# A change to a kernel

A Trainium2 kernel in raw Bass for eight cores. Each change is traced through the code before it is run; then its result is given, and at the end why.

## The inputs

From the reference program:

~~~python
D_MODEL = 1024
BATCH = 2
SEQ = 16384
DEPTH = 4
DEC_BATCH = 8
DEC_SEQ = 32
PAST_LEN = 4096
CHUNK = 64
D_MIX = D_MODEL
D_A = D_MIX // 2
N_A_HEADS = 4
A_HEAD_DIM = D_A // N_A_HEADS
GMLP_CHUNK = 128
D_B = D_MIX // 4
POOL_WINDOWS = (2, 4, 8, 16)
N_POOL_GROUPS = len(POOL_WINDOWS)
POOL_GROUP = D_B // N_POOL_GROUPS
POOL_HIST = max(POOL_WINDOWS) - 1
D_C = D_MIX - D_A - D_B
CONV_W = 3
CONV_HIST = CONV_W - 1
D_IN = 2 * D_A + D_B + 3 * D_C
D_FF = 11 * D_MODEL // 4
EPS = 1e-6
kernel_name = 'hybrid_stream_gmlp_pool_shortconv'
def setup_inputs(seed: int = 0) -> dict:
    key = jax.random.key(seed)
    ks = jax.random.split(key, 24)
    f32 = jnp.float32
    nrm = lambda k, s, sc: jax.random.normal(k, s, f32) * sc
    return {
        'x_prompt': nrm(ks[0], (BATCH, SEQ, D_MODEL), 1.0),
        'x_sample': nrm(ks[1], (DEC_BATCH, DEC_SEQ, D_MODEL), 1.0),
        'state_pool': nrm(ks[2], (DEPTH, DEC_BATCH, POOL_HIST, D_B), 1.0),
        'state_conv': nrm(ks[3], (DEPTH, DEC_BATCH, CONV_HIST, D_C), 1.0),
        'state_ffn_conv': nrm(ks[4], (DEPTH, DEC_BATCH, CONV_HIST, 2 * D_FF), 1.0),
        'norm1_g': 1.0 + nrm(ks[5], (DEPTH, D_MODEL), 0.02),
        'w_in': nrm(ks[6], (DEPTH, D_MODEL, D_IN), D_MODEL ** -0.5),
        'w_s': nrm(ks[7], (DEPTH, N_A_HEADS, GMLP_CHUNK, GMLP_CHUNK), 0.5 * GMLP_CHUNK ** -0.5),
        'b_s': 1.0 + nrm(ks[8], (DEPTH, N_A_HEADS, GMLP_CHUNK), 0.1),
        'w_pool': nrm(ks[9], (DEPTH, N_POOL_GROUPS, POOL_GROUP, POOL_GROUP), POOL_GROUP ** -0.5),
        'pool_scale': 1.0 + nrm(ks[10], (DEPTH, D_B), 0.1),
        'w_conv': nrm(ks[11], (DEPTH, CONV_W, D_C), CONV_W ** -0.5),
        'w_out': nrm(ks[12], (DEPTH, D_MIX, D_MODEL), D_MIX ** -0.5),
        'norm2_g': 1.0 + nrm(ks[13], (DEPTH, D_MODEL), 0.02),
        'w_up': nrm(ks[14], (DEPTH, D_MODEL, 2 * D_FF), D_MODEL ** -0.5),
        'w_fconv': nrm(ks[15], (DEPTH, CONV_W, 2 * D_FF), CONV_W ** -0.5),
        'b_fconv': nrm(ks[16], (DEPTH, 2 * D_FF), 0.02),
        'w_down': nrm(ks[17], (DEPTH, D_FF, D_MODEL), D_FF ** -0.5),
        'final_g': 1.0 + nrm(ks[18], (D_MODEL,), 0.02),
    }
~~~

## The kernel

This version passes the check below. Parts that the changes do not touch are left out, as marked.

~~~python
import numpy as np
import concourse.bass as bass
import concourse.mybir as mybir
from concourse.bass_utils import run_bass_kernel_spmd
F32 = mybir.dt.float32
BF16 = mybir.dt.bfloat16
ALU = mybir.AluOpType
AF = mybir.ActivationFunctionType
D = 1024
KC = 8
DEPTH = 4
DFF = 2816
NJ = 22
NCH = 44
EPS = 1e-6
SAMP = 32
MAIN = 4096
SHIFT = 18
HALO = 384
GAP = 2
PX = 14
NTOK = HALO + MAIN + SHIFT
NOUT = MAIN + SHIFT
TAIL0 = HALO + MAIN
NSLOT = 8
SLOT = KC * 256
SQW = 484
NF = 3
FW = 484
LC = SHIFT + GAP + SAMP
BSW = 128 + LC
O_G1 = 0
O_G2 = O_G1 + DEPTH * KC
O_FG = O_G2 + DEPTH * KC
O_PSC = O_FG + KC
O_WCV = O_PSC + DEPTH * 2
O_WF = O_WCV + DEPTH * 2 * 3
O_BF = O_WF + DEPTH * NCH * 3
O_INVW = O_BF + DEPTH * NCH
O_INVC = O_INVW + 2
O_FLAG = O_INVC + 32
O_EPS = O_FLAG + 1
O_M01 = O_EPS + 1
NCST = O_M01 + 2
class Sched:
    def __init__(self):
        self.progs = {e: [] for e in ("pe", "act", "dve", "pool", "sp")}
        self.count = {}
        self.waited = {e: {} for e in self.progs}
        self.res_w = {}
        self.res_r = {}
        self.cur_phase = {}
        self.prev_phase = {}
    def add_sem(self, name):
        self.count[name] = 0
    def phase_switch(self):
        for s, v in self.cur_phase.items():
            if self.prev_phase.get(s, 0) < v:
                self.prev_phase[s] = v
        self.cur_phase = {}
    def op(self, eng, fn, reads=(), writes=(), sem=None, inc=1, region=False):
        deps = {}
        def add(tok):
            if tok is None:
                return
            s, v = tok
            if deps.get(s, 0) < v:
                deps[s] = v
        for r in reads:
            add(self.res_w.get(r))
        for w in writes:
            add(self.res_w.get(w))
            for s, v in self.res_r.get(w, {}).items():
                add((s, v))
        if region:
            for s, v in self.prev_phase.items():
                add((s, v))
        prog = self.progs[eng]
        waited = self.waited[eng]
        for s, v in deps.items():
            if s == eng == "pe":
                continue
            if waited.get(s, 0) < v:
                waited[s] = v
                prog.append(("wait", s, v))
        semname = sem or eng
        self.count[semname] += inc
        tok = (semname, self.count[semname])
        prog.append(("op", fn, semname, inc))
        for r in reads:
            d = self.res_r.setdefault(r, {})
            if d.get(tok[0], 0) < tok[1]:
                d[tok[0]] = tok[1]
        for w in writes:
            self.res_w[w] = tok
            self.res_r[w] = {}
        if region:
            if self.cur_phase.get(tok[0], 0) < tok[1]:
                self.cur_phase[tok[0]] = tok[1]
        return tok
    def wait_all(self, eng, semnames):
        prog = self.progs[eng]
        for s in semnames:
            v = self.count[s]
            if v > 0 and self.waited[eng].get(s, 0) < v:
                self.waited[eng][s] = v
                prog.append(("wait", s, v))
class Tile:
    def __init__(self, idx, tok0, T, cut, last, out=None):
        self.idx = idx
        self.tok0 = tok0
        self.T = T
        if out is None:
            self.V = self.F = self.Q = self.M = self.D = (0,) * DEPTH
        else:
            self.D = out
            self.V = tuple((max(d - 2, 0) // 128) * 128 for d in out[:-1]) + (out[-1],)
            self.F = tuple(max(d - 18, v) for d, v in zip(out, self.V))
            self.Q = tuple(max(d - 4, v) for d, v in zip(out, self.V))
            self.M = tuple(max(d - 2, v) for d, v in zip(out, self.V))
        self.base = min(self.F) // 32 * 32
        self.cut = cut
        self.first = idx == 0
        self.last = last
        self.nreal = T - (GAP + SAMP if last else 0)
        self.px = PX if last else 0
        self.xn = "x%d" % (idx % 2)
    def units(self, start):
        return [(0, start, self.cut), (1, self.cut, self.T)]
    def nranges(self, l, ui):
        c0, c1 = (self.V[l], self.cut) if ui == 0 else (self.cut, self.T)
        if c1 - c0 <= 512:
            return [(c0, c1)]
        return [(96, c1), (c0, 96)]
def make_tiles():
    ts = [Tile(0, 0, 1024, 608, False, out=(128, 256, 384, 384))]
    for i in range(1, 4):
        ts.append(Tile(i, 1024 + 896 * (i - 1), 896, 448, False))
    t0 = 1024 + 896 * 3
    ts.append(Tile(4, t0, NTOK - t0 + GAP + SAMP, 416, True))
    return ts
class Cols:
    def __init__(self, ap, at):
        self.ap = ap
        self.at = at
    def __getitem__(self, ix):
        c, b = ix[-1], self.at[0]
        return self.ap[ix[:-1] + (slice(c.start - b, c.stop - b),)]
TILES = make_tiles()
def blks(name, c0, c1):
    return ["%s.%d" % (name, b) for b in range(c0 // 32, (c1 + 31) // 32)]
def kblks(name, ks, c0, c1):
    out = []
    for k in ks:
        out += blks("%s.%d" % (name, k), c0, c1)
    return out
ALLK = range(KC)
def build():
    nc = bass.Bass("TRN2", target_bir_lowering=False)
    tiles = TILES
    TMAX = max(t.T for t in tiles)
    TW = max(t.T - t.base for t in tiles)
    T1 = max(t.T for t in tiles if t.idx % 2 == 1)
    NCHK = (TMAX + 127) // 128
    def din(name, shape):
        return nc.dram_tensor(name, list(shape), F32, kind="ExternalInput").ap()
    def dout(name, shape):
        return nc.dram_tensor(name, list(shape), F32, kind="ExternalOutput").ap()
    xT = din("xT", [128, KC, NTOK + GAP + SAMP])
# ... lines 170 to 190 left out
    def sb(name, shape, dt):
        return nc.alloc_sbuf_tensor(name, list(shape), dt)
    cst = sb("cst_t", [128, NCST], F32)
# ... lines 194 to 197 left out
    ones_b = sb("ones_b", [128, 128], BF16)
# ... lines 199 to 201 left out
    ycat_t = sb("m_yc", [128, KC, TW], BF16)
# ... lines 203 to 211 left out
    class Carver:
        def __init__(self):
            self.t = None
            self.off = 0
            self.top = 0
        def skip(self, shape, dt):
            esz = 4 if dt == F32 else 2
            self.off = (self.off + 31) // 32 * 32
            o = self.off
            self.off += int(np.prod(shape[1:])) * esz
            self.top = max(self.top, self.off)
            return (o, shape, dt)
        def view(self, spec):
            o, shape, dt = spec
            n = int(np.prod(shape[1:]))
            if dt == F32:
                ap = self.t[:, o // 4:o // 4 + n]
            else:
                ap = self.t[:].bitcast(BF16)[:, o // 2:o // 2 + n]
            if len(shape) == 3:
                ap = ap.rearrange("p (a b) -> p a b", a=shape[1])
            return ap
    cv = Carver()
    T = TW
# ... lines 236 to 245 left out
    cv.off = 0
# ... lines 247 to 249 left out
    cv.t = sb("union", [128, ub // 4], F32)
    u_b, vt, P, A1, A2, acc, Q, d_b = [cv.view(s) for s in (s_u, s_vt, s_P, s_A1, s_A2, s_acc, s_Q, s_d)]
    hid_t = cv.view(s_hid)
    at = [0]
    u_b, P, A1, A2, acc, Q, d_b, hid, ycat = [Cols(b_, at) for b_ in (u_b, P, A1, A2, acc, Q, d_b, hid_t, ycat_t)]
# ... lines 255 to 260 left out
    def ix(n, dt=F32):
        o = ioff[0]
        ioff[0] += n if dt == F32 else (n + 1) // 2
        assert ioff[0] <= KC * T1
        return xflat[:, o:o + n] if dt == F32 else xflat[:, o:ioff[0]].bitcast(BF16)[:, 0:n]
# ... lines 266 to 269 left out
    bsf = ix(DEPTH * BSW)
    bsh = ix(DEPTH * BSW, BF16)
    bsr = ix(DEPTH * BSW)
    sffn = ix(DEPTH * NCH * 2).rearrange("p (a b) -> p a b", b=2)
    ftmp = ix(DEPTH * NCH).rearrange("p (a b) -> p a b", b=1)
    dum = sb("dum", [128, 1], F32)
    accb = sb("accb", [128, 3, SQW], BF16)
    vf = ycf[0:LC, KC * TW // 2 - 512:KC * TW // 2]
    ps = nc.alloc_psum_tensor("ps", [128, 8, 512], F32)
    sem_names = ["pe", "act", "dve", "pool", "cst", "ia", "ib", "ic", "id", "ie", "if", "ig", "ih", "wp", "xld0_0", "xld0_1", "xldi", "xld1_0", "xld1_1", "misc", "vst"] + \
        ["ring%d" % i for i in range(NSLOT)] + ["st%d" % i for i in range(4)]
    def C(off, n=1):
        return cst[:, off:off + n]
    def emit(wseq):
        S = Sched()
        for n_ in sem_names:
            S.add_sem(n_)
        noted = []
        st = {"bank": 0, "fs": 0, "wc": 0, "wi": 0, "stc": 0, "ab": 0, "sq": 0, "t": 0.0, "in": False, "lim": 3}
        def next_bank():
            b = st["bank"] % 8
            st["bank"] += 1
            return b
        released = {}
        deferred = []
        def pump():
            if wseq is None:
                return
            while st["wi"] < len(wseq):
                i = st["wi"]
                if (i >= NSLOT and not released.get(i - NSLOT)) or i >= st["wc"] + st["lim"]:
                    return
                st["wi"] += 1
                slot = i % NSLOT
                dst, src = ring[:, slot, :], wseq[i]
                S.op("pool", lambda e, dst=dst, src=src: e.dma_start(out=dst, in_=src),
                     writes=["ring%d" % slot], sem="ring%d" % slot, inc=16)
        def wget(src):
            i = st["wc"]
            st["wc"] += 1
            noted.append(src)
            pump()
            assert wseq is None or st["wi"] > i
            return i, "ring%d" % (i % NSLOT), ring[:, i % NSLOT, :]
        def wrel(w):
            released[w[0]] = True
            pump()
        def later(dt, fn):
            deferred.append((st["t"] + dt, fn))
            deferred.sort(key=lambda d_: d_[0])
        def run_deferred(upto):
            if st["in"]:
                return
            st["in"] = True
            while deferred and deferred[0][0] <= upto:
                deferred.pop(0)[1]()
            st["in"] = False
        def ensure():
            run_deferred(float("inf"))
        def mm(mms, reads, writes, region=False):
            run_deferred(st["t"])
            st["t"] += sum(float(np.prod(m_[0].shape[1:])) for m_ in mms) / 2400.0
            def fn(e, mms=mms):
                ins = None
                for (o, l_, r, sta, sto) in mms:
                    ins = e.matmul(o, l_, r, start=sta, stop=sto)
                return ins
            return S.op("pe", fn, reads=reads, writes=writes, region=region)
        def act(out, in_, func, reads, writes, region=False, **kw):
            S.op("act", lambda e: e.activation(out=out, in_=in_, func=func, **kw), reads=reads, writes=writes,
                 region=region)
        def stt(out, in0, scalar, in1, op0, op1, reads, writes, region=False):
            S.op("dve", lambda e: e.scalar_tensor_tensor(out=out, in0=in0, scalar=scalar, in1=in1, op0=op0, op1=op1),
                 reads=reads, writes=writes, region=region)
        def tt(eng, out, in0, in1, op, reads, writes, region=False):
            S.op(eng, lambda e: e.tensor_tensor(out=out, in0=in0, in1=in1, op=op), reads=reads, writes=writes,
                 region=region)
        def dma(out, in_, sem, reads=(), writes=(), region=False):
            S.op("sp", lambda e: e.dma_start(out=out, in_=in_), reads=reads, writes=writes, sem=sem, inc=16,
                 region=region)
        X1 = kblks("x1", ALLK, 0, T1)
        def early():
            for t_, nm in ((phist, "ph"), (qhist, "qh"), (hhist, "hh")):
                S.op("dve", lambda e, t_=t_: e.memset(t_[:], 0.0), writes=["%s%d" % (nm, l) for l in range(DEPTH)])
            S.op("dve", lambda e: e.memset(ones_b[:], 1.0), writes=["ones"])
            dma(cst[:], cst_d, "cst", writes=["cst"])
        def early2():
            for i, (dst, src, nm) in enumerate([
                    (wsTf, wsT_d, "i.ws"), (maskt, mask_d, "i.mk"), (wsCf[0:LC], wsC_d, "i.wc"),
                    (maskC[0:LC], maskC_d, "i.mc"), (bsf, bs2_d, "i.bs"), (sffn, sffn_d, "i.sf"),
                    (pso[:, :, 1, :, :], spool_d, "spool"), (qso[:, :, 1, :, :], sconv_d, "sconv")]):
                dma(dst, src, "i" + "abcdefgh"[i], writes=[nm])
            S.op("pool", lambda e: e.dma_start(out=wpool[:], in_=wpool_d), writes=["wpool"], sem="wp", inc=16)
        def prep():
            nm = DEPTH * 4
            tt("dve", wsT[:], wsTf, maskt.rearrange("p (a b) -> p a b", a=1).broadcast_to([128, nm, 128]), ALU.mult,
               ["i.ws", "i.mk"] + X1, ["wsT"])
            tt("dve", wsC[:], wsCf[0:LC], maskC[0:LC].rearrange("p (a b) -> p a b", a=1).broadcast_to([LC, nm, LC]),
               ALU.mult, ["i.wc", "i.mc"] + X1, ["wsC"])
            S.op("dve", lambda e: e.tensor_copy(out=bsh, in_=bsf), reads=["i.bs"] + X1, writes=["bs_h"])
            S.op("dve", lambda e: e.tensor_copy(out=bsr, in_=bsh), reads=["bs_h"] + X1, writes=["bs_r"])
            tt("dve", bsr, bsf, bsr, ALU.subtract, ["bs_r", "i.bs"] + X1, ["bs_r"])
            S.op("dve", lambda e: e.tensor_scalar(out=bsf, in0=bsh, scalar1=C(O_M01), scalar2=None, op0=ALU.mult),
                 reads=["bs_h", "bs_r"] + X1, writes=["i.bs"])
            stt(bs2[:], bsr, C(O_M01 + 1), bsf, ALU.mult, ALU.add, ["i.bs", "bs_r"] + X1, ["bs2"])
            wf = cst[:, O_WF:O_WF + DEPTH * NCH * 3].rearrange("p (c t) -> p c t", t=3)
            nn = DEPTH * NCH
            tt("dve", fix[:], sffn, wf[:, :, 0:1].broadcast_to([128, nn, 2]), ALU.mult, ["i.sf"] + X1, ["fix"])
            tt("dve", ftmp, sffn[:, :, 1:2], wf[:, :, 1:2], ALU.mult, ["i.sf"] + X1, ["ftmp"])
            tt("dve", fix[:, :, 0:1], fix[:, :, 0:1], ftmp, ALU.add, ["fix", "ftmp"] + X1, ["fixa"])
        def xap(t):
            return xbuf[t.idx % 2]
        class Norm:
            def __init__(self, t, c0, c1, goff, scr, ai, final=None):
                self.t, self.c0, self.c1, self.goff, self.final = t, c0, c1, goff, final
                self.scr, self.ai = scr, ai
                self.n = c1 - c0
                self.k = 0
            def buf(self, i):
                if self.scr == "u":
                    return nq[i][:, 0:self.n], ["nq%d" % i], True
                return yq[i][:, 0:self.n], ["yq%d" % i], False
            def sq(self):
                assert self.n <= SQW
                t, c0, c1, k, n = self.t, self.c0, self.c1, self.k, self.n
                self.k += 1
                x = xap(t)
                xb = blks("%s.%d" % (t.xn, k), c0, c1)
                aap, anm, reg = self.buf(self.ai)
                if k == 0:
                    act(aap, x[:, k, c0:c1], AF.Square, xb, anm, region=reg)
                    return
                st["sq"] += 1
                si = (2 + st["sq"] % 4) if self.scr == "u" else (3 + st["sq"] % 4)
                sap, snm, reg = self.buf(si)
                act(sap, x[:, k, c0:c1], AF.Square, xb, snm, region=reg)
                if k < KC - 1:
                    tt("pool", aap, aap, sap, ALU.add, anm + snm, anm, region=reg)
                else:
                    self.bi = st["ab"] % 3
                    st["ab"] += 1
                    tt("pool", accb[:, self.bi, 0:n], aap, sap, ALU.add, anm + snm, ["accb%d" % self.bi], region=reg)
            def end(self, b=None, step=0):
                c0, c1, n = self.c0, self.c1, self.n
                if b is None:
                    b = next_bank()
                    mm([(ps[:, b, 0:n], ones_b[:], accb[:, self.bi, 0:n], True, True)],
                       ["accb%d" % self.bi, "ones"], ["ps%d" % b])
                rs = blks("rs", c0, c1)
                r = rstd[:, c0:c1]
                act(r, ps[:, b, 0:n], AF.Ln, ["ps%d" % b, "cst"], rs, bias=C(O_EPS), scale=1.0 / D)
                act(r, r, AF.Exp, rs, rs, scale=-0.5)
                for i, p in enumerate(range(0, KC, 2)):
                    if step:
                        later(i * step, lambda p=p: self.scale(p, p + 2))
                    else:
                        self.scale(p, p + 2)
            def scale(self, ka, kb):
                t, c0, c1 = self.t, self.c0, self.c1
                x, rs = xap(t), blks("rs", c0, c1)
                for k in range(ka, kb):
# ... lines 431 to 434 left out
                    else:
                        stt(x[:, k, c0:c1], x[:, k, c0:c1], C(self.goff + k), rstd[:, c0:c1], ALU.mult, ALU.mult,
                            xb + rs, xb)
                        self.final(k)
                if self.final is None and t.last and c1 == t.T and kb == KC:
                    s0 = t.T - SAMP
                    S.op("dve", lambda e: e.memset(h[:, :, s0:s0 + 2], 0.0), writes=kblks("h", ALLK, s0 - 2, s0))
            def direct(self, row, off):
                t, c0, c1, n = self.t, self.c0, self.c1, self.n
                x = xap(t)
                b = next_bank()
                nm = ["dsq%d.%d" % (k, c0) for k in range(KC)]
                for k in range(KC):
                    xb = blks("%s.%d" % (t.xn, k), c0, c1)
                    if k % 2 == 0:
                        act(hid_t[:, row + k, off:off + n], x[:, k, c0:c1], AF.Square, xb, [nm[k]], region=True)
                    else:
                        tt("dve", hid_t[:, row + k, off:off + n], x[:, k, c0:c1], x[:, k, c0:c1], ALU.mult, xb, [nm[k]], region=True)
                mm([(ps[:, b, 0:n], ones_b[:], hid_t[:, row + k, off:off + n], k == 0, k == KC - 1) for k in range(KC)],
                   nm + ["ones"], ["ps%d" % b], region=True)
                return b
        def out_proj(t, units, order, wk, src, srcname, ks, na, nb, side=None, done=None, hold=False, region=False):
            x = xap(t)
            norms = (na, nb)
            left = [KC, KC]
            for g, (m, gi) in enumerate(order):
                ui, c0, c1 = units[gi]
                n = c1 - c0
                ws = [wk(m, k) for k in ks]
                b = next_bank()
                lst = [(ps[:, b, 0:n], ws[i][1], src[:, k, c0:c1], i == 0, i == len(ks) - 1) for i, k in enumerate(ks)]
                rns = sorted(set(w_[0] for w_ in ws))
                cuts = [0, 4, 6, 7, 8] if m == 0 and len(ks) == KC else [0, len(ks)]
                for i, j in zip(cuts, cuts[1:]):
                    mm(lst[i:j], rns + kblks(srcname, ks[i:j], c0, c1), ["ps%d" % b], region=region)
                xb = blks("%s.%d" % (t.xn, m), c0, c1)
                tt("dve", x[:, m, c0:c1], ps[:, b, 0:n], x[:, m, c0:c1], ALU.add, ["ps%d" % b] + xb, xb)
                norms[gi].sq()
                left[gi] -= 1
                if left[gi] == 0:
                    if done is not None:
                        done(gi)
                    if not (hold and gi == 0):
                        later(2.6, norms[gi].end)
                if side is not None:
                    side(g, m, gi)
        def mixer(t, l):
            T, F, Q0, M = t.T, t.F[l], t.Q[l], t.M[l]
            s0 = T - SAMP
            R = dict(region=True)
# ... lines 485 to 489 left out
            def hr(c0, c1):
                return kblks("h", ALLK, c0, c1)
            def fm_mm(rn_, wv, c0, c1, cuts=(0, KC)):
                n = c1 - c0
                b = next_bank()
                for i, j in zip(cuts, cuts[1:]):
                    mm([(ps[:, b, 0:n], wv[:, k, :], h[:, k, 2 + c0:2 + c1], k == 0, k == KC - 1) for k in range(i, j)],
                       [rn_] + kblks("h", range(i, j), c0, c1), ["ps%d" % b])
                return b, n
# ... lines 499 to 506 left out
            chunks = [(a, min(128, T - a)) for a in range(t.V[l], T, 128)]
            def v_chunk(t0, L):
                ci = t0 // 128
                b = next_bank()
                mm([(ps[0:L, b, :], h[:, k, 2 + t0:2 + t0 + L], vw[k // 4][:, k % 4, :], k == 0, k == KC - 1)
                    for k in range(KC)], [v_[1] for v_ in vsl] + hr(t0, t0 + L), ["ps%d" % b])
                act(vt[0:L, ci, :], ps[0:L, b, :], AF.Copy, ["ps%d" % b], ["vt%d" % ci], **R)
                if t.last and L < 128:
                    vfn = kblks("yc", (6, 7), 0, TMAX)
                    act(vf[0:L, :], ps[0:L, b, :], AF.Copy, ["ps%d" % b], vfn)
                    dma(o_v[:, l, :], vf[L - SAMP:L, :], "vst", reads=vfn, writes=["vst"])
            for gi, (ui, c0, c1) in enumerate(units):
                if gi == 1:
                    for c_ in chunks:
                        if c_[0] + c_[1] <= c0:
                            v_chunk(*c_)
                    ensure()
                    if t.first and l == 0:
                        S.wait_all("sp", ["pe"])
                        early2()
                for s_ in range(3):
                    for j in range(2):
                        rn_, wv = fw[3 * s_ + j]
# ... lines 530 to 568 left out
            W = 16 + T + t.px
# ... lines 570 to 577 left out
                e0 = TAIL0 - t.tok0
                act(pso[:, l, 0, :, :], P[:, :, e0:e0 + 16], AF.Copy, allP, ["spool"], **R)
                act(pso[:, l, 1, :, :], P[:, :, T + PX:T + PX + 16], AF.Copy, allP, ["spool"], **R)
            if t.first and l == 0:
                prep()
            for c_ in chunks:
                if c_[0] + c_[1] > units[0][2]:
                    v_chunk(*c_)
            for v_ in vsl:
# ... lines 587 to 617 left out
            nb = Norm(t, units[1][1], units[1][2], O_G2 + l * KC, "u", 1)
            def wk(m, k):
                w = wo[m // 2]
                return w[1], w[2].rearrange("p (t k m) -> p t k m", t=2, k=KC)[:, m % 2, k, :]
            for gi, (ui, q0, q1) in enumerate(units):
# ... lines 623 to 663 left out
                for hd in range(4):
# ... lines 665 to 667 left out
                    for pi, (cs, a, e_) in enumerate(pieces):
                        ci = cs // 128
                        lastp = pi == len(pieces) - 1
                        if cs + 128 > T:
                            L = T - cs
# ... lines 673 to 679 left out
                    tt("dve", ycat[:, hd, q0:q1], ps[:, b, 0:tot], u_b[:, hd, q0:q1], ALU.mult,
                       ["ps%d" % b] + blks("u%d" % hd, q0, q1), blks("yc.%d" % hd, q0, q1), **R)
                for j in range(2):
                    b = next_bank()
                    n = q1 - q0
                    mm([(ps[:, b, 0:n], wpool[:, l * 2 + j, :], d_b[:, j, q0:q1], True, True)],
                       ["d%d0" % j, "d%d1" % j, "wpool"], ["ps%d" % b], region=True)
                    act(ycat[:, 4 + j, q0:q1], ps[:, b, 0:n], AF.Identity, ["ps%d" % b], blks("yc.%d" % (4 + j), q0, q1),
                        scale=C(O_PSC + l * 2 + j))
                for j in range(2):
                    b, n = fm_mm(wgb[1], wgv[:, j, :, :], q0, q1)
                    tt("dve", ycat[:, 6 + j, q0:q1], ps[:, b, 0:n], acc[:, j, q0:q1], ALU.mult,
                       ["ps%d" % b] + blks("acc%d" % j, q0, q1), blks("yc.%d" % (6 + j), q0, q1), **R)
                if gi == 1:
                    wrel(wgb)
                if gi == 0:
                    wo += [wget(w_out_d[l, i]) for i in range(4)]
                def side(g, m, gi_):
                    if gi_ == 1 and m % 2 == 1:
                        wrel(wo[m // 2])
                if gi == 1:
                    na.end(step=1.5)
                out_proj(t, units, [(m, gi) for m in range(KC)], wk, ycat, "yc", range(KC), na, nb, side=side, hold=True)
        def ffn(t, l, nxt):
            units = t.units(t.D[l])
            T = t.T
            NFRONT, NBACK = 4, 2
            plan = [(j, u_) for u_ in units for j in range(NFRONT)]
            plan += [(j, u_) for j in range(NFRONT, NJ - NBACK) for u_ in units]
            plan += [(j, u_) for u_ in units for j in range(NJ - NBACK, NJ)]
            def whole_h():
                ensure()
                if not t.last:
                    act(hhist[:, l, :, :], h[:, :, T:T + 2], AF.Copy, kblks("h", ALLK, T - 2, T), ["hh%d" % l])
            upw = {}
            R = dict(region=True)
            for (j, (ui, c0, c1)) in plan:
                if j not in upw:
                    if j < NFRONT:
                        blk = list(range(NFRONT))
                    elif j >= NJ - NBACK:
                        blk = list(range(NJ - NBACK, NJ))
                    else:
                        blk = [j]
                    for jj in blk:
                        upw[jj] = wget(w_up_d[l, jj])
                rn_, wv = upw[j][1], upw[j][2].rearrange("p (k t m) -> p k t m", k=KC, t=2)
                n = c1 - c0
                banks = []
                for t_ in range(2):
# ... lines 730 to 732 left out
                    for ka, kb in zip(cuts, cuts[1:]):
                        hrd = kblks("h", range(ka, kb), max(c0 - 2, 0), c1) + (["h.hist"] if c0 == 0 else [])
                        mm([(ps[:, b, 0:n + 2], wv[:, k, t_, :], h[:, k, c0:c1 + 2], k == 0, k == KC - 1)
                            for k in range(ka, kb)], [rn_] + hrd, ["ps%d" % b])
                if j == 0 and ui == 0:
                    whole_h()
                fi = st["fs"] % NF
                st["fs"] += 1
                bufs = [fscr[t_][fi][:, 0:n] for t_ in range(2)]
                sbuf_ = fscr[2][fi][:, 0:n]
# ... lines 743 to 754 left out
                for t_ in range(2):
# ... lines 756 to 762 left out
                    if samp:
                        a0 = T - SAMP - c0
                        tt("pool", buf[:, a0:a0 + 2], buf[:, a0:a0 + 2], fix[:, l * NCH + c, :], ALU.add,
                           [rname, "fixa"], [rname], **R)
                    if t_ == 0:
                        act(sbuf_, buf, AF.Silu, [rname], ["f2.%d" % fi], **R)
                tt("pool", hid[:, j, c0:c1], sbuf_, bufs[1], ALU.mult, ["f2.%d" % fi, "f1.%d" % fi],
                   blks("hid.%d" % j, c0, c1), **R)
                if ui == 1:
                    wrel(upw[j])
            def halo_flag(gi):
                if gi:
                    return
                if t.first and l < DEPTH - 1 and t.V[l + 1] < HALO:
                    x = xap(t)
                    a0 = t.V[l + 1]
                    xs = kblks(t.xn, ALLK, a0, HALO)
                    S.op("dve", lambda e: e.tensor_scalar(out=x[:, :, a0:HALO], in0=x[:, :, a0:HALO],
                                                          scalar1=C(O_FLAG), scalar2=None, op0=ALU.mult),
                         reads=xs, writes=xs)
            NSH = 4
            order = [(m, gi) for m in range(NSH) for gi in range(2)]
            order += [(m, gi) for gi in range(2) for m in range(NSH, KC)]
            wd = {}
            gone = [0]
            def wk(m, k):
                c = NJ * m + k
                if c // 16 not in wd:
                    wd[c // 16] = wget(w_dn_d[l, c // 16])
                w = wd[c // 16]
                return w[1], w[2][:, (c % 16) * 128:(c % 16 + 1) * 128]
            xnorm = []
            act(dum[:], C(O_EPS), AF.Ln, [], ["dum"])
            def side(g, m, gi):
                if gi == 1:
                    while gone[0] < (NJ * (m + 1) // 16 if m < KC - 1 else 11):
                        wrel(wd[gone[0]])
                        gone[0] += 1
                if nxt is not None and g < 8:
                    if g % 4 == 0:
                        (a, e_), = nxt.nranges(0, g // 4)
                        xnorm.append(Norm(nxt, a, e_, O_G1, "y", 2))
                    xnorm[-1].sq()
                    xnorm[-1].sq()
                    if g % 4 == 3:
                        later(2.6, xnorm[-1].end)
            nn = []
            for gi, (ui, c0, c1) in enumerate(units):
                if l < DEPTH - 1:
                    (a, e_), = t.nranges(l + 1, gi)
# ... lines 813 to 815 left out
            out_proj(t, units, order, wk, hid, "hid", range(NJ), nn[0], nn[1], side=side, done=halo_flag, region=True)
        def finisher(t, ui, c0, c1):
            x = xap(t)
            a = max(c0, HALO if t.first else 0)
            e_ = min(c1, t.nreal)
            o0 = t.tok0 + a - HALO
            step = 2 if t.last and ui == 1 else KC
            def fin(k):
                if (k + 1) % step:
                    return
                ks = range(k + 1 - step, k + 1)
                k0, k1 = ks[0], ks[-1] + 1
                store(x[:, k0:k1, a:e_], yT_d[:, k0:k1, o0:o0 + e_ - a], kblks(t.xn, ks, a, e_))
                if t.last and ui == 1:
                    store(x[:, k0:k1, t.T - SAMP:t.T], ysT_d[:, k0:k1, :], kblks(t.xn, ks, t.T - SAMP, t.T))
            return fin
        def store(src_ap, dst_ap, reads):
            i = st["stc"] % 4
            st["stc"] += 1
            dma(dst_ap, src_ap, "st%d" % i, reads=reads, writes=["stq%d" % i])
        def load_x(t):
            x = xap(t)
            for si, (c0, c1) in enumerate([(0, t.cut), (t.cut, t.T)]):
                dma(x[:, :, c0:c1], xT[:, :, t.tok0 + c0:t.tok0 + c1], "xld%d_%d" % (t.idx % 2, si),
                    writes=kblks(t.xn, ALLK, c0, c1))
        t0 = tiles[0]
        x0 = xap(t0)
        ca = t0.cut
        dma(x0[:, 0:4, 0:ca], xT[:, 0:4, 0:ca], "xld0_0", writes=kblks(t0.xn, range(4), 0, ca))
        S.op("act", lambda e: e.dma_start(out=x0[:, 4:8, 0:ca], in_=xT[:, 4:8, 0:ca]),
             writes=kblks(t0.xn, range(4, 8), 0, ca), sem="xldi", inc=16)
        early()
        S.wait_all("pool", ["xld0_0"])
        pump()
        S.wait_all("sp", ["xld0_0"])
        dma(x0[:, :, ca:t0.T], xT[:, :, ca:t0.T], "xld0_1", writes=kblks(t0.xn, ALLK, ca, t0.T))
        n0, n1 = [Norm(t0, a, e_, O_G1, "y", 0) for (a, e_) in t0.nranges(0, 0)]
        (a, e_), = t0.nranges(0, 1)
        n2 = Norm(t0, a, e_, O_G1, "y", 1)
        n0.end(n0.direct(0, 0))
        for n_, row, off in ((n1, KC, 0), (n2, 0, n0.n)):
            b_ = n_.direct(row, off)
            later(1.4, lambda n_=n_, b_=b_: n_.end(b_))
        st["lim"] = NSLOT
        pump()
        for ti, t in enumerate(tiles):
            at[0] = t.base
            for l in range(DEPTH):
                S.phase_switch()
# ... lines 865 to 872 left out
        ensure()
        S.wait_all("sp", ["st0", "st1", "st2", "st3", "misc", "vst"])
        return S, noted
    _, wseq = emit(None)
    S, _ = emit(wseq)
    from contextlib import ExitStack
    with ExitStack() as es:
        sems = {n: es.enter_context(nc.semaphore(n)) for n in sem_names}
        block = es.enter_context(nc.Block())
        def replay(engobj, prog):
            for it in prog:
                if it[0] == "wait":
                    engobj.wait_ge(sems[it[1]], it[2])
                else:
                    ins = it[1](engobj)
                    ins.then_inc(sems[it[2]], it[3])
        @block.sync
        def _(e):
            replay(e, S.progs["sp"])
        @block.gpsimd
        def _(e):
            replay(e, S.progs["pool"])
        @block.tensor
        def _(e):
            replay(e, S.progs["pe"])
        @block.scalar
        def _(e):
            replay(e, S.progs["act"])
        @block.vector
        def _(e):
            replay(e, S.progs["dve"])
    return nc
def _fm(a):
    a = np.asarray(a, np.float32)
    n = a.shape[-1] // 128
    a = a.reshape(a.shape[:-1] + (n, 128))
    return np.ascontiguousarray(np.moveaxis(a, -1, 0))
# ... lines 910 to 940 left out
    bs = f("b_s")
# ... lines 942 to 949 left out
    wp = f("w_pool")
# ... lines 951 to 979 left out
_CACHE = {}
def run(inp):
# ... lines 982 to 987 left out
    sp = np.asarray(inp["state_pool"], np.float32)
# ... lines 989 to 1011 left out
    R = res.results
    nb = 8 // nseg
# ... lines 1014 to 1021 left out
    def pool_out(a):
        return a[:, :, :, 1:].transpose(1, 3, 2, 0).reshape(DEPTH, 15, 256)
    def conv_out(a):
        return a.transpose(1, 3, 2, 0).reshape(DEPTH, 2, 256)
    def ffn_out(a):
        return a.transpose(1, 3, 2, 0).reshape(DEPTH, 2, 2 * DFF)
# ... lines 1028 to 1037 left out
def kernel(**inputs):
    return run(inputs)
~~~

## The check

Each version is built for the chip and then run in the instruction-level simulator with its race detector on. The run must end, and the outputs must be finite and agree with the reference within bounds. A version can fail by a data race, a semaphore race, a deadlock, NaN or inf, wrong values, a read of memory that it has not written, or a refusal by the build. The simulator fills memory that was never written with NaN and refuses most reads of bytes that still belong to an earlier tile. The race detector takes semaphore waits and drains, with what follows from them, as order. Queue order serves between TensorE's matmuls and transposes, except in the row-tile case below; on another engine it does not order a compute instruction's write after an earlier compute instruction's read, whatever the distance. It also counts as data races, when nothing orders them, two engines on one PSUM bank and 32-partition quadrant, reads included; two matmuls from different row tiles of one tiling mode into one bank and quadrant; and two Pool instructions in which different Q7 cores both read or both write the same 16 partitions, the cores being counted from each operand's start partition. A wait on an engine's compute instruction covers its earlier compute instructions. Most reads of SBUF or PSUM bytes last written under another tensor's name are refused, padding included.

## Change 1, to the kernel above

~~~diff
--- before.py
+++ after.py
@@ -276,7 +276,7 @@
     accb = sb("accb", [128, 3, SQW], BF16)
     vf = ycf[0:LC, KC * TW // 2 - 512:KC * TW // 2]
     ps = nc.alloc_psum_tensor("ps", [128, 8, 512], F32)
-    sem_names = ["pe", "act", "dve", "pool", "cst", "ia", "ib", "ic", "id", "ie", "if", "ig", "ih", "wp", "xld0_0", "xld0_1", "xldi", "xld1_0", "xld1_1", "misc", "vst"] + \
+    sem_names = ["pe", "act", "dve", "pool", "cst", "ia", "ib", "ic", "id", "ie", "if", "ig", "ih", "wp", "xld0_0", "xld0_1", "xldi", "xldj", "xld1_0", "xld1_1", "misc", "vst"] + \
         ["ring%d" % i for i in range(NSLOT)] + ["st%d" % i for i in range(4)]
     def C(off, n=1):
         return cst[:, off:off + n]
@@ -367,11 +367,11 @@
             tt("dve", wsC[:], wsCf[0:LC], maskC[0:LC].rearrange("p (a b) -> p a b", a=1).broadcast_to([LC, nm, LC]),
                ALU.mult, ["i.wc", "i.mc"] + X1, ["wsC"])
             S.op("dve", lambda e: e.tensor_copy(out=bsh, in_=bsf), reads=["i.bs"] + X1, writes=["bs_h"])
-            S.op("dve", lambda e: e.tensor_copy(out=bsr, in_=bsh), reads=["bs_h"] + X1, writes=["bs_r"])
-            tt("dve", bsr, bsf, bsr, ALU.subtract, ["bs_r", "i.bs"] + X1, ["bs_r"])
+            tt("dve", bsr, bsf, bsh, ALU.subtract, ["bs_h", "i.bs"] + X1, ["bs_r"])
             S.op("dve", lambda e: e.tensor_scalar(out=bsf, in0=bsh, scalar1=C(O_M01), scalar2=None, op0=ALU.mult),
                  reads=["bs_h", "bs_r"] + X1, writes=["i.bs"])
             stt(bs2[:], bsr, C(O_M01 + 1), bsf, ALU.mult, ALU.add, ["i.bs", "bs_r"] + X1, ["bs2"])
+        def prep2():
             wf = cst[:, O_WF:O_WF + DEPTH * NCH * 3].rearrange("p (c t) -> p c t", t=3)
             nn = DEPTH * NCH
             tt("dve", fix[:], sffn, wf[:, :, 0:1].broadcast_to([128, nn, 2]), ALU.mult, ["i.sf"] + X1, ["fix"])
@@ -380,9 +380,9 @@
         def xap(t):
             return xbuf[t.idx % 2]
         class Norm:
-            def __init__(self, t, c0, c1, goff, scr, ai, final=None):
+            def __init__(self, t, c0, c1, goff, scr, ai, final=None, tail="dve"):
                 self.t, self.c0, self.c1, self.goff, self.final = t, c0, c1, goff, final
-                self.scr, self.ai = scr, ai
+                self.scr, self.ai, self.tail = scr, ai, tail
                 self.n = c1 - c0
                 self.k = 0
             def buf(self, i):
@@ -404,11 +404,11 @@
                 sap, snm, reg = self.buf(si)
                 act(sap, x[:, k, c0:c1], AF.Square, xb, snm, region=reg)
                 if k < KC - 1:
-                    tt("pool", aap, aap, sap, ALU.add, anm + snm, anm, region=reg)
+                    tt("pool" if k < KC - 2 else self.tail, aap, aap, sap, ALU.add, anm + snm, anm, region=reg)
                 else:
                     self.bi = st["ab"] % 3
                     st["ab"] += 1
-                    tt("pool", accb[:, self.bi, 0:n], aap, sap, ALU.add, anm + snm, ["accb%d" % self.bi], region=reg)
+                    tt(self.tail, accb[:, self.bi, 0:n], aap, sap, ALU.add, anm + snm, ["accb%d" % self.bi], region=reg)
             def end(self, b=None, step=0):
                 c0, c1, n = self.c0, self.c1, self.n
                 if b is None:
@@ -439,20 +439,22 @@
                 if self.final is None and t.last and c1 == t.T and kb == KC:
                     s0 = t.T - SAMP
                     S.op("dve", lambda e: e.memset(h[:, :, s0:s0 + 2], 0.0), writes=kblks("h", ALLK, s0 - 2, s0))
-            def direct(self, row, off):
+            def direct(self, both, buf, off):
                 t, c0, c1, n = self.t, self.c0, self.c1, self.n
                 x = xap(t)
-                b = next_bank()
                 nm = ["dsq%d.%d" % (k, c0) for k in range(KC)]
                 for k in range(KC):
                     xb = blks("%s.%d" % (t.xn, k), c0, c1)
-                    if k % 2 == 0:
-                        act(hid_t[:, row + k, off:off + n], x[:, k, c0:c1], AF.Square, xb, [nm[k]], region=True)
+                    if k % 2 == 0 or not both:
+                        act(buf[:, k, off:off + n], x[:, k, c0:c1], AF.Square, xb, [nm[k]], region=both)
                     else:
-                        tt("dve", hid_t[:, row + k, off:off + n], x[:, k, c0:c1], x[:, k, c0:c1], ALU.mult, xb, [nm[k]], region=True)
-                mm([(ps[:, b, 0:n], ones_b[:], hid_t[:, row + k, off:off + n], k == 0, k == KC - 1) for k in range(KC)],
-                   nm + ["ones"], ["ps%d" % b], region=True)
-                return b
+                        tt("dve", buf[:, k, off:off + n], x[:, k, c0:c1], x[:, k, c0:c1], ALU.mult, xb, [nm[k]], region=both)
+                def fin():
+                    b = next_bank()
+                    mm([(ps[:, b, 0:n], ones_b[:], buf[:, k, off:off + n], k == 0, k == KC - 1) for k in range(KC)],
+                       nm + ["ones"], ["ps%d" % b], region=both)
+                    self.end(b)
+                return fin
         def out_proj(t, units, order, wk, src, srcname, ks, na, nb, side=None, done=None, hold=False, region=False):
             x = xap(t)
             norms = (na, nb)
@@ -469,6 +471,8 @@
                     mm(lst[i:j], rns + kblks(srcname, ks[i:j], c0, c1), ["ps%d" % b], region=region)
                 xb = blks("%s.%d" % (t.xn, m), c0, c1)
                 tt("dve", x[:, m, c0:c1], ps[:, b, 0:n], x[:, m, c0:c1], ALU.add, ["ps%d" % b] + xb, xb)
+                if side is not None:
+                    side(g, m, gi)
                 norms[gi].sq()
                 left[gi] -= 1
                 if left[gi] == 0:
@@ -476,8 +480,6 @@
                         done(gi)
                     if not (hold and gi == 0):
                         later(2.6, norms[gi].end)
-                if side is not None:
-                    side(g, m, gi)
         def mixer(t, l):
             T, F, Q0, M = t.T, t.F[l], t.Q[l], t.M[l]
             s0 = T - SAMP
@@ -521,9 +523,9 @@
                         if c_[0] + c_[1] <= c0:
                             v_chunk(*c_)
                     ensure()
-                    if t.first and l == 0:
-                        S.wait_all("sp", ["pe"])
-                        early2()
+                    if t.first and l < 2:
+                        (prep, prep2)[l]()
+                        st["lim"] = NSLOT
                 for s_ in range(3):
                     for j in range(2):
                         rn_, wv = fw[3 * s_ + j]
@@ -578,8 +580,6 @@
                 e0 = TAIL0 - t.tok0
                 act(pso[:, l, 0, :, :], P[:, :, e0:e0 + 16], AF.Copy, allP, ["spool"], **R)
                 act(pso[:, l, 1, :, :], P[:, :, T + PX:T + PX + 16], AF.Copy, allP, ["spool"], **R)
-            if t.first and l == 0:
-                prep()
             for c_ in chunks:
                 if c_[0] + c_[1] > units[0][2]:
                     v_chunk(*c_)
@@ -680,16 +680,16 @@
                     tt("dve", ycat[:, hd, q0:q1], ps[:, b, 0:tot], u_b[:, hd, q0:q1], ALU.mult,
                        ["ps%d" % b] + blks("u%d" % hd, q0, q1), blks("yc.%d" % hd, q0, q1), **R)
                 for j in range(2):
+                    b, n = fm_mm(wgb[1], wgv[:, j, :, :], q0, q1)
+                    tt("dve", ycat[:, 6 + j, q0:q1], ps[:, b, 0:n], acc[:, j, q0:q1], ALU.mult,
+                       ["ps%d" % b] + blks("acc%d" % j, q0, q1), blks("yc.%d" % (6 + j), q0, q1), **R)
+                for j in range(2):
                     b = next_bank()
                     n = q1 - q0
                     mm([(ps[:, b, 0:n], wpool[:, l * 2 + j, :], d_b[:, j, q0:q1], True, True)],
                        ["d%d0" % j, "d%d1" % j, "wpool"], ["ps%d" % b], region=True)
                     act(ycat[:, 4 + j, q0:q1], ps[:, b, 0:n], AF.Identity, ["ps%d" % b], blks("yc.%d" % (4 + j), q0, q1),
                         scale=C(O_PSC + l * 2 + j))
-                for j in range(2):
-                    b, n = fm_mm(wgb[1], wgv[:, j, :, :], q0, q1)
-                    tt("dve", ycat[:, 6 + j, q0:q1], ps[:, b, 0:n], acc[:, j, q0:q1], ALU.mult,
-                       ["ps%d" % b] + blks("acc%d" % j, q0, q1), blks("yc.%d" % (6 + j), q0, q1), **R)
                 if gi == 1:
                     wrel(wgb)
                 if gi == 0:
@@ -699,20 +699,30 @@
                         wrel(wo[m // 2])
                 if gi == 1:
                     na.end(step=1.5)
-                out_proj(t, units, [(m, gi) for m in range(KC)], wk, ycat, "yc", range(KC), na, nb, side=side, hold=True)
+                out_proj(t, units, [(m, gi) for m in range(KC)], wk, ycat, "yc", [0, 1, 2, 3, 6, 7, 4, 5], na, nb, side=side, hold=True)
         def ffn(t, l, nxt):
             units = t.units(t.D[l])
             T = t.T
-            NFRONT, NBACK = 4, 2
+            narrow = t.first and l > 0
+            NFRONT, NBACK = 6 if t.first and l > 1 else 4, 3 if narrow else 2
             plan = [(j, u_) for u_ in units for j in range(NFRONT)]
             plan += [(j, u_) for j in range(NFRONT, NJ - NBACK) for u_ in units]
             plan += [(j, u_) for u_ in units for j in range(NJ - NBACK, NJ)]
             def whole_h():
                 ensure()
+            def keep_h():
                 if not t.last:
                     act(hhist[:, l, :, :], h[:, :, T:T + 2], AF.Copy, kblks("h", ALLK, T - 2, T), ["hh%d" % l])
             upw = {}
             R = dict(region=True)
+            xnorm = []
+            sqs = []
+            if nxt is not None:
+                for i in range(2):
+                    (a, e_), = nxt.nranges(0, i)
+                    xnorm.append(Norm(nxt, a, e_, O_G1, "y", 2, tail="pool"))
+                    sqs += [xnorm[-1].sq] * KC
+            held = []
             for (j, (ui, c0, c1)) in plan:
                 if j not in upw:
                     if j < NFRONT:
@@ -723,6 +733,8 @@
                         blk = [j]
                     for jj in blk:
                         upw[jj] = wget(w_up_d[l, jj])
+                if j == NFRONT and ui == 0:
+                    keep_h()
                 rn_, wv = upw[j][1], upw[j][2].rearrange("p (k t m) -> p k t m", k=KC, t=2)
                 n = c1 - c0
                 banks = []
@@ -734,8 +746,9 @@
                         hrd = kblks("h", range(ka, kb), max(c0 - 2, 0), c1) + (["h.hist"] if c0 == 0 else [])
                         mm([(ps[:, b, 0:n + 2], wv[:, k, t_, :], h[:, k, c0:c1 + 2], k == 0, k == KC - 1)
                             for k in range(ka, kb)], [rn_] + hrd, ["ps%d" % b])
-                if j == 0 and ui == 0:
-                    whole_h()
+                    if j == 1 and t_ == 0 and ui == 0:
+                        whole_h()
+                        held.pop()()
                 fi = st["fs"] % NF
                 st["fs"] += 1
                 bufs = [fscr[t_][fi][:, 0:n] for t_ in range(2)]
@@ -764,10 +777,16 @@
                         a0 = T - SAMP - c0
                         tt("pool", buf[:, a0:a0 + 2], buf[:, a0:a0 + 2], fix[:, l * NCH + c, :], ALU.add,
                            [rname, "fixa"], [rname], **R)
-                    if t_ == 0:
-                        act(sbuf_, buf, AF.Silu, [rname], ["f2.%d" % fi], **R)
-                tt("pool", hid[:, j, c0:c1], sbuf_, bufs[1], ALU.mult, ["f2.%d" % fi, "f1.%d" % fi],
-                   blks("hid.%d" % j, c0, c1), **R)
+                def gate(j=j, c0=c0, c1=c1, sbuf_=sbuf_, bufs=bufs, fi=fi):
+                    act(sbuf_, bufs[0], AF.Silu, ["f0.%d" % fi], ["f2.%d" % fi], **R)
+                    tt("pool", hid[:, j, c0:c1], sbuf_, bufs[1], ALU.mult, ["f2.%d" % fi, "f1.%d" % fi],
+                       blks("hid.%d" % j, c0, c1), **R)
+                if j == 0 and ui == 0:
+                    held.append(gate)
+                else:
+                    gate()
+                if NFRONT <= j < NJ - NBACK and sqs and (ui == 1 or narrow):
+                    sqs.pop(0)()
                 if ui == 1:
                     wrel(upw[j])
             def halo_flag(gi):
@@ -780,7 +799,7 @@
                     S.op("dve", lambda e: e.tensor_scalar(out=x[:, :, a0:HALO], in0=x[:, :, a0:HALO],
                                                           scalar1=C(O_FLAG), scalar2=None, op0=ALU.mult),
                          reads=xs, writes=xs)
-            NSH = 4
+            NSH = 5
             order = [(m, gi) for m in range(NSH) for gi in range(2)]
             order += [(m, gi) for gi in range(2) for m in range(NSH, KC)]
             wd = {}
@@ -791,21 +810,14 @@
                     wd[c // 16] = wget(w_dn_d[l, c // 16])
                 w = wd[c // 16]
                 return w[1], w[2][:, (c % 16) * 128:(c % 16 + 1) * 128]
-            xnorm = []
             act(dum[:], C(O_EPS), AF.Ln, [], ["dum"])
             def side(g, m, gi):
                 if gi == 1:
                     while gone[0] < (NJ * (m + 1) // 16 if m < KC - 1 else 11):
                         wrel(wd[gone[0]])
                         gone[0] += 1
-                if nxt is not None and g < 8:
-                    if g % 4 == 0:
-                        (a, e_), = nxt.nranges(0, g // 4)
-                        xnorm.append(Norm(nxt, a, e_, O_G1, "y", 2))
-                    xnorm[-1].sq()
-                    xnorm[-1].sq()
-                    if g % 4 == 3:
-                        later(2.6, xnorm[-1].end)
+                if nxt is not None and g in (0, 2):
+                    xnorm[g // 2].end()
             nn = []
             for gi, (ui, c0, c1) in enumerate(units):
                 if l < DEPTH - 1:
@@ -841,23 +853,25 @@
         t0 = tiles[0]
         x0 = xap(t0)
         ca = t0.cut
-        dma(x0[:, 0:4, 0:ca], xT[:, 0:4, 0:ca], "xld0_0", writes=kblks(t0.xn, range(4), 0, ca))
-        S.op("act", lambda e: e.dma_start(out=x0[:, 4:8, 0:ca], in_=xT[:, 4:8, 0:ca]),
-             writes=kblks(t0.xn, range(4, 8), 0, ca), sem="xldi", inc=16)
+        dma(x0[:, 0:4, 96:ca], xT[:, 0:4, 96:ca], "xld0_0", writes=kblks(t0.xn, range(4), 96, ca))
+        S.op("act", lambda e: e.dma_start(out=x0[:, 4:8, 96:ca], in_=xT[:, 4:8, 96:ca]),
+             writes=kblks(t0.xn, range(4, 8), 96, ca), sem="xldi", inc=16)
         early()
         S.wait_all("pool", ["xld0_0"])
         pump()
-        S.wait_all("sp", ["xld0_0"])
+        dma(x0[:, :, 0:96], xT[:, :, 0:96], "xldj", writes=kblks(t0.xn, ALLK, 0, 96))
         dma(x0[:, :, ca:t0.T], xT[:, :, ca:t0.T], "xld0_1", writes=kblks(t0.xn, ALLK, ca, t0.T))
         n0, n1 = [Norm(t0, a, e_, O_G1, "y", 0) for (a, e_) in t0.nranges(0, 0)]
         (a, e_), = t0.nranges(0, 1)
         n2 = Norm(t0, a, e_, O_G1, "y", 1)
-        n0.end(n0.direct(0, 0))
-        for n_, row, off in ((n1, KC, 0), (n2, 0, n0.n)):
-            b_ = n_.direct(row, off)
-            later(1.4, lambda n_=n_, b_=b_: n_.end(b_))
-        st["lim"] = NSLOT
+        n0.direct(True, hid_t, 0)()
+        fins = []
+        later(6.0, lambda: fins.extend([n1.direct(False, ycat_t, n2.n), n2.direct(False, ycat_t, 0)]))
+        later(9.0, lambda: [f() for f in fins])
+        st["lim"] = 5
         pump()
+        S.wait_all("sp", ["ring3", "ring4"])
+        early2()
         for ti, t in enumerate(tiles):
             at[0] = t.base
             for l in range(DEPTH):
~~~

### Trace

1. The hunks in order:
- A semaphore `xldj` is added.
- `prep` drops one copy and computes `bsr` from `bsf` and `bsh`. The `fix` part becomes `prep2`.
- `Norm` gets `tail`, the engine for the adds at k = 6 and 7.
- `direct` takes a buffer and returns `fin`. `out_proj` calls `side` before `sq`.
- `early2` and its SP wait on `pe` leave the mixer. `prep` and `prep2` run at `gi == 1` for l = 0 and 1, with `lim` 8.
- The gate matmuls precede the pool matmuls, and `ks` is reordered.
- In ffn, `NFRONT`, `NBACK` and `NSH` change. `whole_h` is split, the first gate is held, and the next tile's squares move into the up loop.
- At the start, x loads are split at column 96, `n1` and `n2` square into `ycat_t`, `lim` is 5, and SP waits on `ring3` and `ring4`.

2. prep. Does `tt("dve", bsr, bsf, bsh, ALU.subtract, ["bs_h", "i.bs"] + X1, ["bs_r"])` lose a link? It reads both names, so DVE waits for the copy. The following write of `bsf` declares `writes=["i.bs"]` and picks up the subtraction's read token, and `op` skips self-waits only for "pe". The mixed fp32 and bf16 inputs sit in SBUF; DVE computes in fp32. `prep` runs before the `gi` loop that uses `wsT`, `wsC` and `bs2`.

3. prep2 moves to layer 1 of tile 0. `fix` is read only under `samp`, which belongs to the last tile. `sffn` lies in the x1 buffer, so tile 1's `load_x` must be emitted after `prep2`. Emitted later, it writes the X1 names that `prep2` reads, and waits. Its call lies in left-out lines 865 to 872, so this place stays open and is not guessed.

4. The tail on DVE. With `aap` last written by Pool, the DVE add reads and writes `anm` and waits for Pool; it reads `snm` and waits for ACT. The next ACT write to that scratch sees the DVE read token. `accb` rotates over three names, and the ones-matmul reads `accb%d`. For "u" the operation passes `region=reg`, so the DVE token enters `cur_phase`. Both inputs start at partition 0. Nothing is left unordered.

5. Start-up loads. Blocks are 32 columns and 96 = 3·32, so `0:96` and `96:ca` share no name. Range list for tile 0, layer 0: V = 0, cut = 608, width 608 > 512, so n0 = (96, 608), n1 = (0, 96) and n2 = (608, 1024), widths 512, 96, 416. n0 waits `xld0_0` and `xldi`, n1 waits `xldj`, n2 waits `xld0_1`. Later use of `xld0_0` by tile 2 carries waits on the x0 readers, which had waited for 16. No mixed count can satisfy a wait.

6. SP waits `ring3` and `ring4`. The first `pump` issues slots 0 to 2 under limit 3; with `lim` 5 slots 3 and 4 follow. Pool waits only on `xld0_0` before them, whose DMA was issued on SP earlier. Can another increment meet `ring3 >= 16`? Request 11 needs release of request 3 and waits on PE readers that themselves waited for 16. The first emit has counts of 0 and emits no wait. This closes deadlock and semaphore race together.

7. `n1` and `n2` squares in `ycat_t`. n2 takes columns 0 to 416, n1 takes 416 to 512; TW = 1024 − 96 = 928. They carry names `dsq…`, not `yc…`, and no region. Is the later ycat write unordered with the PE reads? The DVE write reads `ps%d` of a later matmul, so its PE wait covers the earlier ones-matmuls. The ACT write of rows 4 and 5 likewise reads a later bank. The PE read waited for ACT's squares, which orders the write pair too. The last-tile `vf` copy is far later and also waits on PE.

8. Is h of columns 0 to 95 written before it is read? After n0, `st["t"]` = 8·512/2400 = 1.707, so the deadlines are 7.707 and 10.707. `v_chunk` for chunk (0, 128) is called before `ensure()`. The first half of the mixer makes at least six `fm_mm` calls through `fw[3 * s_ + j]`, if each printed pair has its matmul in the left-out lines. F[0] = max(128 − 18, 0) = 110, so a width is at most 498 and costs at most 1.66: at most 1.707 + 9.96 = 11.67. Even from column 126 the total is 11.35, above 10.707. `mm` calls `run_deferred(st["t"])` before `S.op` looks up names, so the first v_chunk matmul sees `fins` already emitted. The unit itself, taken from F as the tile base suggests, begins in block 3, which n0 covers. The margin is about 0.6 to 1 µs of the emit-time count, which is deterministic.

9. The nested call. Inside the deferred function `st["in"]` is True, so `f()`'s `mm` does not recurse. `next_bank` in `v_chunk` ran first; the fins take the next two banks, and each bank has its own name. Both directs finish before `fins` is walked, as 7.707 sorts before 10.707.

10. Mixer reorder. `lst` pairs `ws[i]` with `k` from the same `ks`, and `ks[i:j]` names the cut's rows, so [0,1,2,3,6,7,4,5] sums the same products. `wrel(wgb)` at `gi == 1` still follows its last `fm_mm`.

11. ffn ring counts. Front of 6: the four `wo` blocks are released by the last `side`, so six of eight slots are held. Back of 3 fits. Down: m = 4 at gi 1 releases 110 // 16 = 6 chunks, so gi 0 of m = 5 to 7 holds chunks 6 to 10, five. The assertion in `wget` holds. Releases in `side` follow the emitted matmuls.

12. Held gate. At j = 0, unit 0 it is stored; at j = 1, `t_ == 0`, unit 0 `held.pop()()` runs before `fi` for j = 1 is chosen. Both buffers are bound as defaults. `f0.%d` as Silu's name matches the pattern of `f1.%d`; the defining lines are left out. `keep_h` at j = NFRONT follows `whole_h`, and no h write of the next tile is emitted until `side`. Unit 0 reads h only up to the cut, which `na.end(step=1.5)` finishes by 4.5, against about 11 µs of `out_proj` matmuls. Unit 1 comes after `ensure`.

13. Next-tile squares. Sixteen calls are queued. Ordinary tile: j = 4 to 19 with `ui == 1` gives 16 pops exactly. Tile 0, last layer: j = 6 to 18, both units, 26 chances. Both norms use `yq2`, but the first finishes into `accb` before the second starts. If yq aliases ycat, ACT writes while PE may still read `out_proj` operands? `whole_h` makes ACT's `Ln` wait for the ones-matmul after the last `out_proj` matmul. That closes it. The next mixer's DVE write follows PE, which waited on `accb`. `xnorm[0].end()` is emitted at g = 0, before nn[1] reuses that accb index, and names order the reuse.

14. Weighing. No printed line gives a failure. The riskiest new accesses are the unnamed squares in `ycat_t`, closed by the PE waits through `ps%d`, and h columns 0 to 95, closed by `run_deferred(st["t"])` at 11.35 to 11.67. The open place is tile 1's load against `prep2`; if the load came first, `prep2` would read wrong values. The forecast is that this version passes.

Verdict before the run: it passes the check (chance of passing: 80 in 100).

### Result

The version passed the check. It also gave the right result on a Trainium2 chip.

## Why change 1 passed

A near version failed with a data race:

~~~text
RaceCondition: Single-core race (core 0)
WRITE(union) without proper synchronization with prior op READ(union) which is PE instruction #62, but this WRITE is only synchronized with PE instructions through #48.
Prior Instruction I-7271 :  PE Matmult out=[dt.float32@ps_set:[[4096, 128], [1, 96]]] in=[dt.bfloat16@union_set+12064:[[30304, 128], [1, 96]], dt.bfloat16@ones_b_set:[[128, 128], [1, 128]]] start_tensor_calc=False stop_tensor_calc=False tile_size=(128, 128) tile_position=(0, 0) 
[cut]
~~~

From that version to this one:

~~~diff
--- before.py
+++ after.py
@@ -440,5 +440,5 @@
                     s0 = t.T - SAMP
                     S.op("dve", lambda e: e.memset(h[:, :, s0:s0 + 2], 0.0), writes=kblks("h", ALLK, s0 - 2, s0))
-            def direct(self, both, row, off):
+            def direct(self, both, buf, off):
                 t, c0, c1, n = self.t, self.c0, self.c1, self.n
                 x = xap(t)
@@ -447,11 +447,11 @@
                     xb = blks("%s.%d" % (t.xn, k), c0, c1)
                     if k % 2 == 0 or not both:
-                        act(hid_t[:, row + k, off:off + n], x[:, k, c0:c1], AF.Square, xb, [nm[k]], region=True)
+                        act(buf[:, k, off:off + n], x[:, k, c0:c1], AF.Square, xb, [nm[k]], region=both)
                     else:
-                        tt("dve", hid_t[:, row + k, off:off + n], x[:, k, c0:c1], x[:, k, c0:c1], ALU.mult, xb, [nm[k]], region=True)
+                        tt("dve", buf[:, k, off:off + n], x[:, k, c0:c1], x[:, k, c0:c1], ALU.mult, xb, [nm[k]], region=both)
                 def fin():
                     b = next_bank()
-                    mm([(ps[:, b, 0:n], ones_b[:], hid_t[:, row + k, off:off + n], k == 0, k == KC - 1) for k in range(KC)],
-                       nm + ["ones"], ["ps%d" % b], region=True)
+                    mm([(ps[:, b, 0:n], ones_b[:], buf[:, k, off:off + n], k == 0, k == KC - 1) for k in range(KC)],
+                       nm + ["ones"], ["ps%d" % b], region=both)
                     self.end(b)
                 return fin
@@ -865,7 +865,7 @@
         (a, e_), = t0.nranges(0, 1)
         n2 = Norm(t0, a, e_, O_G1, "y", 1)
-        n0.direct(True, 0, 0)()
+        n0.direct(True, hid_t, 0)()
         fins = []
-        later(6.0, lambda: fins.extend([n1.direct(False, KC, 0), n2.direct(False, 0, n0.n)]))
+        later(6.0, lambda: fins.extend([n1.direct(False, ycat_t, n2.n), n2.direct(False, ycat_t, 0)]))
         later(9.0, lambda: [f() for f in fins])
         st["lim"] = 5
~~~

The easiest place to break is the squares of `n1` and `n2`, which `later(6.0, ...)` emits inside the first mixer, after `S.phase_switch()`. With `region=True`, `op` adds only the tokens of `prev_phase` to those that the names give, while the deferred matmuls enter `cur_phase`. A mixer write to the union in that phase gets no token for them from the region rule, and the `dsq` names match no printed mixer buffer. A wait on a later PE instruction, as through a `ps%d` name, would cover them.

This version passes `ycat_t`, a separate tensor, with `region=both` False. The DVE and ACT writes to `ycat` each read the `ps%d` of a later matmul. That PE wait covers the ones-matmuls, since a wait on an engine's compute instruction covers its earlier compute instructions.

The near version put the squares in `hid_t`, a union view. Its message names a PE read of `union_set+12064` with width 96. That width is `n1`, and 12064 = 13·928 is row KC + 5 at `off` 0. The unordered write is cut from the message; it is likely one of the mixer's region writes. It was synchronised with PE only through #48, against read #62. The original kernel emitted these matmuls before the first `S.phase_switch()`, so `prev_phase` held them. That the region rule gives no token is read from the code of `op` and `phase_switch`; #48 ends the fifth projection, so the message points to a mixer write emitted after the squares and before these matmuls.

The trace in hindsight. The forecast was right. Step 7 decided it: the PE wait through `ps%d` orders the reuse of `ycat_t`. It did not set out the phase rule, nor that in the union a mixer write is emitted between the squares and their matmuls.

Step 14's "unnamed squares" is false: they carry `dsq%d.%d`, as step 7 says.

The other numbers recount: TW 928; deadlines 7.707 and 10.707 against 11.35 to 11.67; 110 // 16 = 6; 16 pops and 26 chances.

Step 8 rested on left-out projection lines, step 12 on the left-out definition of `rname`, and steps 3 and 14 left `load_x` against `prep2` open. The pass settles these for the simulator, and the correct chip run agrees. "Wrong values" had the load come first is a guess, not run.

To carry over. When scratch work is deferred past a phase switch, check that later writers of that memory get a token for it: a scheduler that waits only on the previous phase misses readers emitted in the current one. Moving the scratch to another tensor needs its own check that the next writers are ordered after the reads, as by a wait on a later compute instruction of the reading engine.
